# A change to a kernel

A Trainium2 kernel in raw Bass. Each change is traced through the code before it is run; then its result is given, and at the end why.

## The inputs

From the reference program:

~~~python
D_MODEL = 2048
BATCH = 1
SEQ = 256
DEPTH = 2
N_EVEN = (DEPTH + 1) // 2
N_ODD = DEPTH // 2
HEAD_DIM = 128
FOX_HEADS = (D_MODEL // 2) // HEAD_DIM
RET_HEADS = (D_MODEL // 2) // HEAD_DIM
FOX_WIDTH = FOX_HEADS * HEAD_DIM
RET_WIDTH = RET_HEADS * HEAD_DIM
Q_BLOCK = 128
RET_CHUNK = 128
S5_WIDTH = D_MODEL // 2
S5_GROUP = 16
S5_GROUPS = S5_WIDTH // S5_GROUP
S5_STATE = 64
CONV_WIDTH = D_MODEL // 2
CONV_K = 3
MEM_LEN = 256
XA_HEADS = 4
XA_HEAD_DIM = 128
XA_WIDTH = XA_HEADS * XA_HEAD_DIM
D_FF = 4 * D_MODEL
EVEN_IN = 3 * FOX_WIDTH + FOX_HEADS + 4 * RET_WIDTH
ODD_IN = S5_WIDTH + 3 * CONV_WIDTH
MIX_OUT = FOX_WIDTH + RET_WIDTH
EPS = 1e-6
ROPE_BASE = 10000.0
kernel_name = 'hybrid_fox_retnet_s5_shortconv_trunk'
F32 = jnp.float32
~~~

The reference program's inputs, by name, type and shape:

~~~text
x: float32 [1, 256, 2048]
mem: float32 [1, 256, 2048]
norm_mix: float32 [2, 2048]
norm_xattn: float32 [2, 2048]
norm_mlp: float32 [2, 2048]
norm_mem: float32 [2048]
norm_final: float32 [2048]
ab_w_in: float32 [1, 2048, 7176]
ab_b_forget: float32 [1, 8]
ab_w_out: float32 [1, 2048, 2048]
cd_w_in: float32 [1, 2048, 4096]
s5_a_re: float32 [1, 64, 64]
s5_a_im: float32 [1, 64, 64]
s5_b_re: float32 [1, 64, 64, 16]
s5_b_im: float32 [1, 64, 64, 16]
s5_c_re: float32 [1, 64, 16, 64]
s5_c_im: float32 [1, 64, 16, 64]
s5_d: float32 [1, 64, 16]
s5_log_step: float32 [1, 64, 64]
s5_w_glu: float32 [1, 1024, 1024]
conv_w: float32 [1, 3, 1024]
cd_w_out: float32 [1, 2048, 2048]
xa_wq: float32 [2, 2048, 512]
xa_wkv: float32 [2, 2048, 1024]
xa_wo: float32 [2, 512, 2048]
mlp_w1: float32 [2, 2048, 8192]
mlp_w2: float32 [2, 8192, 2048]
~~~

## The kernel

This version passes the check below. Parts that the changes do not touch are left out, as marked.

~~~python
from contextlib import ExitStack
import concourse.bass as bass
import numpy as np
from concourse import mybir
F32 = mybir.dt.float32
F32R = mybir.dt.float32r
BF16 = mybir.dt.bfloat16
I32 = mybir.dt.int32
ACT = mybir.ActivationFunctionType
ALU = mybir.AluOpType
AX = mybir.AxisListType
P = 128
D = 2048
L = 256
TOK = L // P
NB = 512
BLOCKS = D // NB
# ... lines 18 to 21 left out
RING = 4
# ... lines 23 to 30 left out
MIX, XAT, MLP, MEM = 0, 32, 64, 96
# ... lines 32 to 39 left out
    def bump(self, what, k=1):
        self.n[what] = self.n.get(what, 0) + k
        return self.at(what)
# ... lines 43 to 66 left out
def trunk(nc, x, mem, norm_mix, norm_xattn, norm_mlp, norm_mem, norm_final, ab_w_in, ab_b_forget,
# ... lines 68 to 71 left out
    with ctx:
        def sb(name, shape, dt=F32):
            return ctx.enter_context(nc.sbuf_tensor(name, shape, dt))
        def sem(name):
            return ctx.enter_context(nc.semaphore(name))
# ... lines 77 to 79 left out
        yt = [sb(f"yt_{n}", [P, 16, L], F32R) for n in ("hi", "lo")]
        raw = sb("raw", [P, RING, 4, NB])
        whi = sb("whi", [P, RING, 2, NB], F32R)
        wlo = sb("wlo", [P, RING, 2, NB], F32R)
        ident = sb("ident", [P, P])
        mask = sb("mask", [P, P])
        cs = sb("cs", [P, 2, TOK, HD // 2])
        gain = sb("gain", [P, 7 * 16 + 24])
# ... lines 88 to 103 left out
        memt = view(0, 4096, "p (t n) -> p t n", t=TOK)
# ... lines 105 to 150 left out
        wf2 = yt[0][:, 0, :].rearrange("p (k n) -> p k n", n=16)
# ... lines 152 to 170 left out
        CAb = [yt[n][:, 4 * b:4 * b + 4, :].rearrange("p k n -> p (k n)").bitcast(F32)
# ... lines 172 to 184 left out
        tp = ctx.enter_context(nc.psum_tensor("tp", [P, 2, NB], F32))
# ... lines 186 to 189 left out
        ca_d = nc.dram_tensor("ca_d", [P, Q, 2, 144], F32, kind="Internal").ap()
        k_d = nc.dram_tensor("k_d", [GC, G, 240], F32, kind="Internal").ap()
        u_d = nc.dram_tensor("u_d", [2, Q * GC, L], F32, kind="Internal").ap()
        r_d = nc.dram_tensor("r_d", [1, L], F32, kind="Internal").ap()
        kv_d = nc.dram_tensor("kv_d", [2, P, 1024], F32, kind="Internal").ap()
        t_d = nc.dram_tensor("t_d", [P, G, GW], F32, kind="Internal").ap()
# ... lines 196 to 201 stand in the diff
        lo_ready = sem("lo_ready")
        half_used = sem("half_used")
        acc_free = [sem(f"acc_free{p}") for p in range(2)]
        tp_full = sem("tp_full")
        tp_free = [sem(f"tp_free{b}") for b in range(2)]
        at_full = sem("at_full")
        at_free = [sem(f"at_free{b}") for b in range(2)]
        hi_put = sem("hi_put")
# ... lines 210 to 216 left out
        cst = {n: sem(f"ld_{n}") for n in ("id", "cst", "grow", "mrow", "mem", "x", "s5", "ff", "tri", "skip", "gf")}
# ... lines 218 to 220 left out
        mem_in = [sem(f"mem_in{b}") for b in range(BLOCKS)]
# ... lines 222 to 287 left out
        def tp_token(p):
            return tp_free[p.n["tp"] % 2], p.at("tp", 0, by=2) + 1
# ... lines 290 to 310 left out
        def _(sp):
            p = Place()
            p.n = {"half": 0, "unit": 0}
            def slab(i, src, first=False):
                if not first:
                    sp.wait_ge(lo_ready, p.at("half", 2 * i + 2 - 8))
                sp.dma_start(raw[:, i], src.rearrange("(k p) n -> p k n", p=P)).then_inc(raw_landed[i], 16)
            def load(kind, w, cols, order=(0, 1, 2, 3), row0=0, first=False, hook=None):
                for i in range(RING):
                    if kind == "query":
                        sp.wait_ge(lo_ready, p.at("half", 2 * i + 2 - 8))
                        for e, (hh, kh) in enumerate(Q_ORDER[2 * i:2 * i + 2]):
                            sp.dma_start(half_weights(raw, kind, 2 * i + e),
                                         w[kh * 1024:(kh + 1) * 1024, hh * P:(hh + 1) * P]
                                         .rearrange("(k p) n -> p k n", p=P)).then_inc(raw_landed[i], 16)
                        continue
                    if kind == "heads":
                        if not first:
                            sp.wait_ge(lo_ready, p.at("half", 2 * i + 2 - 8))
                        sp.dma_start(raw[:, i].rearrange("p a (b n) -> p (a b) n", b=2),
# ... lines 331 to 333 left out
                                     .rearrange("(k p) n -> p k n", p=P)).then_inc(raw_landed[i], 16)
# ... lines 335 to 337 left out
                    if kind == "mixed" and i < 2:
                        if not first:
                            sp.wait_ge(lo_ready, p.at("half", 2 * i + 2 - 8))
                        for b in range(2):
                            sp.dma_start(raw[:, i, 2 * b:2 * b + 2], w[i * 256:(i + 1) * 256, b * NB:(b + 1) * NB]
                                         .rearrange("(k p) n -> p k n", p=P)).then_inc(raw_landed[i], 16)
# ... lines 344 to 346 left out
                    elif kind == "pair":
                        c, r = cols[i % 2], (i // 2) * NB
                    elif kind == "seq":
# ... lines 350 to 354 left out
                    slab(i, w[rows, cc], first)
# ... lines 356 to 381 left out
            def mlp(layer, apart=()):
                def step(c, first=False, t0=None):
                    w1, w2 = mlp_w1[layer], mlp_w2[layer]
# ... lines 385 to 394 left out
                    step(r + 1)
                    p.leave(trips)
                for v, c in enumerate(apart):
                    step(c, t0=32 * v)
                step(CHUNKS - 1)
# ... lines 400 to 411 stand in the diff
                        .then_inc(cst["grow"], 16)
# ... lines 413 to 421 stand in the diff
                             (bfor[:, :], ab_b_forget[0:1, :].to_broadcast([P, 8]))):
                sp.dma_start(dst, src).then_inc(cst["cst"], 16)
            for b in range(BLOCKS):
                sp.dma_start(h[:, :, b * NB:(b + 1) * NB], x[0].rearrange("(t p) n -> p t n", p=P)[
                    :, :, b * NB:(b + 1) * NB]).then_inc(x_in[b], 16)
            load("full", xa_wkv[0], [NB])
            for n in range(2):
                load("full", xa_wkv[1], [n * NB])
# ... lines 430 to 480 left out
        def _(pe):
            p = Place()
            p.n = {"half": 0, "unit": 0, "block": 0, "tp": 0, "hid": 0}
            x_tok, y_tok = {}, {}
            def first_unit(src, tok, after):
                hi, lo = src
                for i, (blk, kt0, opens, closes) in enumerate(plan("full")):
                    w = i % RING
# ... lines 489 to 497 stand in the diff
                        pe.matmul(a, lo[:, kt0 + kk, c], whi[:, w, kk], start=False, stop=False)
                    pe.wait_ge(lo_ready, i + 1)
                    for a, kk, c in parts:
                        last = pe.matmul(a, hi[:, kt0 + kk, c], wlo[:, w, kk], start=False, stop=closes and kk == 1)
                    last.then_inc(half_used, 1)
# ... lines 503 to 506 left out
            def unit(kind, src, tok, after=None, order=(0, 1, 2, 3), kbase=0):
                hi, lo = src
                for i, (blk, kt0, opens, closes) in enumerate(plan(kind, order, kbase)):
# ... lines 510 to 513 left out
                    for kk in range(2):
                        if kt0 + kk in tok:
                            wait_tp_read(pe, tok.pop(kt0 + kk))
                        for t in range(TOK):
                            a = acc[:, 2 * par + t, :]
                            xh, xl = (s[:, kt0 + kk, t * P:(t + 1) * P] for s in (hi, lo))
                            w = i % RING
                            pe.matmul(a, xh, whi[:, w, kk], start=opens and kk == 0, stop=False)
                            pe.matmul(a, xh, wlo[:, w, kk], start=False, stop=False)
                            last = pe.matmul(a, xl, whi[:, w, kk], start=False, stop=closes and kk == 1)
# ... lines 524 to 529 left out
            def final_pair(tok):
                hi, lo = yt
                steps = plan("pair")
                def half(i, t):
                    blk, kt0, opens, closes = steps[i]
                    par = (p.n["block"] + blk) % 2
                    for kk in range(2):
                        a = acc[:, 2 * par + t, :]
                        xh, xl = (s[:, kt0 + kk, t * P:(t + 1) * P] for s in (hi, lo))
                        w = i % RING
                        pe.matmul(a, xh, whi[:, w, kk], start=opens and kk == 0, stop=False)
                        pe.matmul(a, xh, wlo[:, w, kk], start=False, stop=False)
                        last = pe.matmul(a, xl, whi[:, w, kk], start=False, stop=closes and kk == 1)
# ... lines 543 to 559 left out
            def open_tp():
                n = p.n["tp"]
                if n >= 2:
                    pe.wait_ge(tp_free[n % 2], p.at("tp", 0, by=2))
                return tp[:, n % 2, :]
            def close_tp(last):
                last.then_inc(tp_full, 1)
# ... lines 567 to 577 stand in the diff
                    for kk in range(2):
                        for t in range(TOK):
                            last = pe.transpose(bank[:, kk * L + t * P:kk * L + (t + 1) * P],
                                                src[:, t, (2 * b + kk) * P:(2 * b + kk + 1) * P], ident[:, :])
                    token = close_tp(last)
                    tokens.append(token)
                    if tok is not None:
                        tok[kt0 + 2 * b] = tok[kt0 + 2 * b + 1] = token
                return tokens
# ... lines 587 to 599 left out
            def fill(n):
                for _ in range(n):
                    mm(at[0:32, 0, 0:L], idle[:, 0:32], idle)
            pe.wait_ge(idle_set, 1)
            fill(2)
            pe.wait_ge(cst["id"], 16)
            pe.wait_ge(cst["mrow"], 16)
            close_tp(pe.transpose(open_tp()[:, 0:16], mrow[0:16, :], ident[0:16, 0:16]))
            def gain_rows():
# ... lines 609 to 619 stand in the diff
                bank = open_at()
                close_at(pe.transpose(bank[:, 0:96], s5row[0:96, :], ident[0:96, 0:96]))
                for r in range(2):
                    bank = open_at()
                    for t in range(4):
                        last = pe.transpose(bank[:, t * P:(t + 1) * P], craw[:, r, t, :], ident[:, :])
                    close_at(last)
            def s5_factors(v):
# ... lines 628 to 631 left out
                for t in range(2):
                    for r in range(2):
                        block = pb[:, r, 4 * t:4 * t + 4, :] if v == 2 else s5b[:, r, 8 * (2 * v + t):8 * (2 * v + t + 1), :]
                        last = pe.transpose(bank[:, (2 * t + r) * P:(2 * t + r + 1) * P],
                                            block.rearrange("p a b -> p (a b)"), ident[:, :])
# ... lines 637 to 657 left out
            for u in range(4):
                def after(i, u=u):
# ... lines 660 to 662 left out
                    if u == 0 and i in (0, 2, 4):
                        mem_block(1 + i // 2)
# ... lines 665 to 669 left out
                if u:
                    unit("full", yt, y_tok, after)
                else:
                    first_unit(yt, y_tok, after)
# ... lines 674 to 687 left out
            def forget_sums():
                pe.wait_ge(ff_log, 1)
                pe.wait_ge(cst["tri"], 16)
# ... lines 691 to 699 left out
            def ret_out(g, hh):
                b = hh % 2
                pe.wait_ge(at_free[decayed[hh][0]], decayed[hh][1])
                bank = open_tp()
                mm(bank[:, 0:P], pT[:, b, 0:P], vn[:, 0, hh * P:(hh + 1) * P])
                mm(bank[:, P:L], pT[:, b, P:L], vn[:, 0, hh * P:(hh + 1) * P], True, False)
                close_tp(mm(bank[:, P:L], pT[:, b, L:L + P], vn[:, 1, hh * P:(hh + 1) * P], False, True))
# ... lines 707 to 819 left out
            def attention_and_out(layer, first_after):
                turned = {}
                b0 = p.n["block"]
                def scores(hh):
                    if hh % 2:
                        pe.wait_ge(acc_free[(b0 + hh // 2) % 2], (b0 + hh // 2) // 2 + 1)
                    else:
                        pe.wait_ge(q_ready, 2 * layer + hh // 2 + 1)
# ... lines 828 to 879 left out
            def wide_unit(tok, after):
                n0, par_ = p.n["at"], p.n["block"] % 2
                banks = [at[:, (n0 + d) % 2, :] for d in range(2)] + [acc[:, 2 * par_ + d, :] for d in range(2)]
                for i in range(HALVES):
                    for kt in (2 * i, 2 * i + 1):
                        if kt in tok:
                            wait_tp_read(pe, tok.pop(kt))
# ... lines 887 to 908 left out
            def hidden_unit(tok, after):
                b0 = p.n["block"]
                for i in range(HALVES):
# ... lines 912 to 914 left out
                    for kt in range(k0, k0 + 8):
                        if kt in tok:
                            wait_tp_read(pe, tok.pop(kt))
# ... lines 918 to 936 left out
            def mlp(final, params=None, tables=None):
                apart = TAB_CHUNKS if tables else ()
                trips = CHUNKS - 2 - len(apart)
                def step(first, last, beside=None, t0=0):
# ... lines 941 to 961 left out
                    if last and final:
                        final_pair(y_tok)
                    else:
                        unit("pair", yt, y_tok, last_after if last else u_after(3))
                step(True, False, params)
                with pe.Fori(0, trips) as r:
                    p.enter(r, dict(STEP_RATES, his=0))
# ... lines 969 to 1010 left out
            def conv_steps(o, i):
# ... lines 1012 to 1015 left out
                if prev and prev[0] == "gb" and i == 1:
                    wait_freed(pe, p, 1)
                    transpose_block(onat, y_tok, 8 + 4 * prev[1])
# ... lines 1019 to 1033 left out
            def gated(b):
                pe.wait_ge(ssm_ready, b + 1)
                transpose_block(sg[:, :, b * NB:(b + 1) * NB], y_tok, 4 * b)
            unit("pair", yt, y_tok, lambda i: odd_after(8, i), kbase=8)
            unit("pair", yt, y_tok, conv_out, kbase=8)
            unit("seq", xt, x_tok, lambda i: gated(0) if i == 6 else None)
            unit("pair", yt, y_tok, lambda i: gated(1) if i == 1 else None)
# ... lines 1041 to 1045 left out
            unit("pair", yt, y_tok, last_out)
# ... lines 1047 to 1049 left out
        def _(act):
            p = Place()
            p.n = {"half": 0, "unit": 0, "block": 0, "tp": 0, "his": 0, "at": 0, "hid": 0}
            p.n.update({f"slab{b}": 0 for b in range(RING)})
            steps = [0]
            def link(ins):
                steps[0] += 1
                ins.then_inc(act_step, 1)
# ... lines 1058 to 1065 stand in the diff
                    act.wait_ge(half_used, p.at("half", i - RING + 1))
                act.activation(split_weights(whi, kind, i), half_weights(raw, kind, i), ACT.Copy)\
                   .then_inc(hi_ready, 1)
            def unit(kind="full", slot=None):
                for i in range(HALVES):
                    split(i, kind)
# ... lines 1072 to 1076 left out
            def scaled(dst, row, func=ACT.Copy, back=1, off=0):
                act.wait_ge(half_used, p.at("half", off))
                act.wait_ge(*((rstd_ready, row + 1) if row < 8 else (rstd8, 1)))
                par = parity(p, back)
                for t in range(TOK):
                    last = act.activation(dst[:, t, :], acc[:, 2 * par + t, :], func, scale=rstd[:, row, t:t + 1])
                last.then_inc(acc_free[par], 1)
            def hi_parts(dst, kt0, row=None, banks=(0, 1)):
                for b in banks:
                    act.wait_ge(tp_full, p.at("tp", 1))
                    bank = tp[:, p.n["tp"] % 2, :]
                    if row is None:
                        last = act.activation(dst[0][:, kt0 + 2 * b:kt0 + 2 * b + 2, :],
                                              bank.rearrange("p (k n) -> p k n", k=2), ACT.Copy)
                    else:
                        for kk in range(2):
                            kt = kt0 + 2 * b + kk
                            last = act.activation(dst[0][:, kt, :], bank[:, kk * L:(kk + 1) * L], ACT.Copy,
                                                  scale=gain[:, row + kt:row + kt + 1])
                    last.then_inc(hi_put, 1)
                    p.bump("his")
                    p.bump("tp")
            def copy_tp(dsts):
                for dst, w in dsts:
                    act.wait_ge(tp_full, p.at("tp", 1))
                    act.activation(dst, tp[:, p.n["tp"] % 2, 0:w], ACT.Copy).then_inc(tp_free[p.n["tp"] % 2], 1)
# ... lines 1103 to 1105 left out
            def squares(src, n):
# ... lines 1107 to 1109 left out
                for t in range(TOK):
                    last = act.activation(junk[:, t], src[:, t, n * NB:(n + 1) * NB], ACT.Square,
# ... lines 1112 to 1118 left out
                squares(h, n)
            def at_copy(copies):
                n = p.n["at"]
                act.wait_ge(at_full, n + 1)
                for dst, src in copies(at[:, n % 2, :]):
# ... lines 1124 to 1135 stand in the diff
                    for r in range(2):
                        at_copy(lambda bank: [(s5c[:, r].rearrange("p q c -> p (q c)"), bank)])
                if t == SIN_T:
                    act.wait_ge(s5_par, 1)
                    act.activation(par[:, par_of["sin"], :], par[:, par_of["th"], :], ACT.Sin)
                    act.activation(par[:, par_of["cos"], :], par[:, par_of["ph"], :], ACT.Sin).then_inc(s5_sin, 1)
            def s5_tables(t):
# ... lines 1143 to 1151 left out
                act.activation(ksb[:, 112:240], at[2 * 2 * GC:P, n % 2, 0:GW], ACT.Copy).then_inc(k_part, 1)
# ... lines 1153 to 1161 left out
            for u in range(4):
                def slot(i, u=u):
                    if u == 0 and i == 0:
                        hi_parts(yt, 0, MEM, (1,))
                    if u == 0 and i in (1, 4, 6):
                        hi_parts(yt, 2 * max(i, 2), MEM)
                    if u == 0 and i == 3:
                        for c0, w in ((0, 96), (112, 24)):
                            act.wait_ge(tp_full, p.at("tp", 1))
                            act.activation(gain[:, c0:c0 + w], tp[:, p.n["tp"] % 2, 0:w], ACT.Copy)\
                               .then_inc(tp_free[p.n["tp"] % 2], 1)
                            p.bump("tp")
                    if u == 0 and i in (2, 4, 5, 6):
                        squares(memt, (2, 4, 5, 6).index(i))
# ... lines 1176 to 1179 left out
                    if u in (1, 3) and i == 5:
                        if u == 1:
                            copy_tp([(flat(kvk[:, 2 * b:2 * b + 2, :]), 2 * L) for b in range(2)])
                        else:
                            act.wait_ge(tp_full, p.at("tp", 2))
# ... lines 1185 to 1189 left out
                    if i == 7:
                        if u == 0:
                            for b in range(2):
                                act.wait_ge(tp_free[b], gains_put[b])
                        hi_parts(xt, 4 * u, MIX)
                        if u == 3:
                            n = p.n["tp"]
                            act.wait_ge(tp_free[(n - 4) % 2], (n - 4) // 2 + 1)
                            act.wait_ge(tp_free[(n - 3) % 2], (n - 3) // 2 + 1)
                            act.dma_start(kv_d[0], kst).then_inc(kv_out, 16)
                unit("full", slot)
            def softmax_exp(causal, scale=None, row=None):
                n, m = p.n["at"], p.bump("sm") - 1
                act.wait_ge(sm_max, m + 1)
                for t in range(TOK):
                    c = slice(t * P, t * P + (t + 1) * P) if causal else slice(t * L, (t + 1) * L)
                    last = act.activation(pr[:, m % 2, c], (pr[:, m % 2] if causal else at[:, n % 2])[:, c], ACT.Exp,
                                          scale=scale if row is None else rstd[:, row, t:t + 1],
# ... lines 1208 to 1212 left out
            def hi_head(kt):
                act.wait_ge(tp_full, p.at("tp", 1))
                act.activation(yt[0][:, kt, :], tp[:, p.n["tp"] % 2, 0:L], ACT.Copy).then_inc(hi_put, 1)
                p.bump("his")
                p.bump("tp")
            def fox_slots(g, i):
# ... lines 1219 to 1222 left out
                elif i == 7:
# ... lines 1224 to 1226 left out
                elif i == 8:
                    hi_head(4 * g + 1)
                    copy_turned(2, L + P)
                elif i == 9:
# ... lines 1231 to 1235 left out
            def even_slots(e, i):
                prev = E_UNITS[e - 1] if e else None
                if e == 0 and i == 3:
                    act.wait_ge(half_used, p.at("half"))
                    act.wait_ge(cst["ff"], 16)
                    act.activation(wf2[:, :, 0:8], wff[:, :, 0:8], ACT.Copy).then_inc(ff_hi, 1)
# ... lines 1242 to 1291 left out
            def ro_copy(hh):
                act.wait_ge(tp_full, p.at("tp", 1))
                b = p.n["tp"] % 2
                act.activation(ro[:, :, hh * P:(hh + 1) * P], tp[:, b, 0:L].rearrange("p (t n) -> p t n", t=TOK),
                               ACT.Copy).then_inc(tp_free[b], 1)
# ... lines 1297 to 1443 left out
            def odd_slots(o, i):
# ... lines 1445 to 1458 left out
                if prev and prev[0] == "gb" and i == 5:
                    for b in range(2):
                        act.wait_ge(gb_prod, 2 * prev[1] + b + 1)
                        act.activation(yt[0][:, 8 + 4 * prev[1] + 2 * b:8 + 4 * prev[1] + 2 * b + 2, :],
                                       cv[:, 2 * b:2 * b + 2, :], ACT.Copy).then_inc(hi_put, 1)
# ... lines 1464 to 1502 left out
            def last_slots(i):
# ... lines 1504 to 1507 left out
                if i in (3, 5):
                    hi_parts(xt, 0 if i == 3 else 4, XAT + 16)
            unit("pair", last_slots)
            def xq1_first(i):
                if i == 1:
                    h_squares(2, 2)
                if i in (2, 3):
                    hi_parts(xt, 8 + 4 * (i - 2), XAT + 16)
# ... lines 1516 to 1522 left out
            for t in range(TOK):
# ... lines 1524 to 1535 left out
                act.activation(hb, hb, ACT.Copy, scale=rstd[:, 7, t:t + 1]).then_inc(fin_act, 1)
# ... lines 1537 to 1539 left out
        def _(dve):
            dve.memset(idle[:, :], 0.0).then_inc(idle_set, 1)
            p = Place()
            p.n = {"half": 0, "unit": 0, "block": 0, "tp": 0, "his": 0, "at": 0, "hid": 0}
# ... lines 1544 to 1548 left out
            def unit(kind="full", slot=None, ahead=None):
                for i in range(HALVES):
                    if ahead:
                        ahead(i)
                    dve.wait_ge(hi_ready, p.at("half", i + 1))
                    dve.tensor_tensor(split_weights(wlo, kind, i), half_weights(raw, kind, i),
                                      split_weights(whi, kind, i).bitcast(F32), ALU.subtract).then_inc(lo_ready, 1)
# ... lines 1556 to 1560 left out
            def lo_parts(dst, kt0, row=None, src=None, banks=(0, 1)):
                for b in banks:
                    dve.wait_ge(hi_put, p.at("his", 1))
                    bk = p.n["tp"] % 2
                    kt = kt0 + 2 * b
                    if row is None:
                        v = tp[:, bk, :].rearrange("p (k n) -> p k n", k=2) if src is None else src[:, 2 * b:2 * b + 2, :]
                        last = dve.tensor_tensor(dst[1][:, kt:kt + 2, :], v, dst[0][:, kt:kt + 2, :].bitcast(F32),
                                                 ALU.subtract)
                    else:
                        for kk in range(2):
                            last = dve.scalar_tensor_tensor(
                                out=dst[1][:, kt + kk, :], in0=tp[:, bk, kk * L:(kk + 1) * L],
                                scalar=gain[:, row + kt + kk:row + kt + kk + 1],
                                in1=dst[0][:, kt + kk, :].bitcast(F32), op0=ALU.mult, op1=ALU.subtract)
                    last.then_inc(tp_free[bk], 1)
                    p.bump("his")
                    p.bump("tp")
            def add_block(n, blk_back, off, row=None):
                dve.wait_ge(half_used, p.at("half", off))
                par_ = parity(p, blk_back)
                for t in range(TOK):
                    hb = h[:, t, n * NB:(n + 1) * NB]
                    if row is None:
                        last = dve.tensor_tensor(hb, acc[:, 2 * par_ + t, :], hb, ALU.add)
                    else:
                        last = dve.scalar_tensor_tensor(out=hb, in0=acc[:, 2 * par_ + t, :],
                                                        scalar=rstd[:, row, t:t + 1], in1=hb,
# ... lines 1589 to 1597 left out
                ms, sd, r, e = (nrm[:, k, at_:at_ + w] for k in range(4))
                link(dve.reciprocal(r, sd))
                link(dve.tensor_tensor(e, r, r, ALU.mult))
                link(dve.scalar_tensor_tensor(out=e, in0=e, scalar=-0.5, in1=ms, op0=ALU.mult, op1=ALU.mult))
                return dve.scalar_tensor_tensor(out=dst, in0=e, scalar=1.5, in1=r, op0=ALU.add, op1=ALU.mult)
            def rms(m, count):
# ... lines 1604 to 1609 stand in the diff
                    p.bump("at", 3)
                if t == SIN_T - 1:
                    dve.wait_ge(s5_lam, 1)
                    dve.reciprocal(par[:, par_of["t2"], :], par[:, par_of["t1"], :]).then_inc(s5_inv, 1)
            def re_tables(t):
# ... lines 1615 to 1645 left out
                elif part == 1:
# ... lines 1647 to 1652 left out
                elif part == 2:
# ... lines 1654 to 1661 left out
            for u in range(4):
                def slot(i, u=u):
                    if u == 0 and i == 0:
                        lo_parts(yt, 0, MEM, banks=(1,))
                    if u == 0 and i in (1, 4, 6):
                        lo_parts(yt, 2 * max(i, 2), MEM)
# ... lines 1668 to 1675 left out
                    if i == 7:
                        if u == 0:
                            for b in range(2):
                                dve.wait_ge(tp_free[b], gains_put[b])
                        lo_parts(xt, 4 * u, MIX)
                unit("full", slot)
            def softmax_max(causal, scale=None, row=None, ahead=0):
                n, m = p.n["at"] + ahead, p.bump("sm") - 1
                dve.wait_ge(at_full, n + 1)
                if causal:
                    if m % 4 == 0:
                        dve.wait_ge(fb_ready, m // 4 + 1)
                    for t in range(TOK):
                        c = slice(t * P, t * P + (t + 1) * P)
                        last = dve.tensor_tensor_reduce(pr[:, m % 2, c], at[:, n % 2, c], fbias[m // 4][:, m % 4, c],
                                                        1.0, -3.0e38, ALU.add, ALU.max,
                                                        smx[:, m % 2, 2, t:t + 1])
                    last.then_inc(at_free[n % 2], 1)
                    dve.wait_ge(at_free[n % 2], n // 2 + 1)
                else:
                    for t in range(TOK):
                        c = slice(t * L, (t + 1) * L)
                        last = dve.tensor_reduce(smx[:, m % 2, 2, t:t + 1], at[:, n % 2, c], AX.X, ALU.max)
                    link(last)
                if row is None:
                    dve.tensor_scalar(smx[:, m % 2, 0, :], smx[:, m % 2, 2, :], -scale, None, ALU.mult)\
                       .then_inc(sm_max, 1)
                else:
                    dve.tensor_tensor(smx[:, m % 2, 0, :], smx[:, m % 2, 2, :], rstd[:, row, :], ALU.mult)\
                       .then_inc(sm_max, 1)
# ... lines 1706 to 1715 left out
            def lo_head(kt, turned=1):
                p.bump("tp", turned)
                dve.wait_ge(hi_put, p.at("his", 1))
                b = p.n["tp"] % 2
                dve.tensor_tensor(yt[1][:, kt, :], tp[:, b, 0:L], yt[0][:, kt, :].bitcast(F32), ALU.subtract)\
                   .then_inc(tp_free[b], 1)
# ... lines 1722 to 1739 left out
            def ro_stats(hh):
                n = p.n["tp"]
                dve.wait_ge(tp_free[n % 2], n // 2 + 1)
# ... lines 1743 to 1751 left out
            def even_slots(e, i):
                prev = E_UNITS[e - 1] if e else None
                two_back = E_UNITS[e - 2] if e >= 2 else None
                if e == 0 and i == 4:
# ... lines 1756 to 1758 left out
                    dve.wait_ge(cst["id"], 16)
                    dve.tensor_tensor(twin[:, :], ident[0:16, 0:8], ident[0:16, 8:16], ALU.add).then_inc(ff_split, 1)
# ... lines 1761 to 1771 left out
                if e == 1 and i == 4:
# ... lines 1773 to 1775 left out
                    dve.wait_ge(cst["cst"], 48)
# ... lines 1777 to 1807 left out
                if two_back and two_back[0] == "rg" and i == 4:
                    lo_parts(yt, 8 + 4 * two_back[1])
# ... lines 1810 to 1838 left out
            def pair_slots(i, row, by=None):
# ... lines 1840 to 1843 left out
                if i == 4:
                    lo_parts(xt, 8, row)
                if i == 6:
                    lo_parts(xt, 12, row)
            def attention_and_out(layer, first, m, mlp_row):
                def query_slots(i):
                    first(i)
                    if i == 6:
                        dve.wait_ge(rstd_ready, m + 1)
                        for row, f in ((9 + layer, SCALE), (11 + layer, -SCALE)):
                            last = dve.tensor_scalar(rstd[:, row, :], rstd[:, m, :], f, None, ALU.mult)
                        link(last)
# ... lines 1856 to 1865 stand in the diff
                        lo_head(0)
                        softmax_norm(False)
                    if i == 2:
                        lo_head(1)
                        softmax_max(False, row=11 + layer)
# ... lines 1871 to 1881 left out
            def mlp(layer, m, next_row, final, params=None, tables=None):
                n_wide = p.n["at"]
                p.bump("at", 2)
                def hidden_sum(hh, wide=False):
# ... lines 1886 to 1891 left out
                    if wide and hh == 2:
                        dve.wait_ge(wide_done, 1 + 2 * layer)
# ... lines 1894 to 1900 left out
                def hidden_lo(j, kt0):
                    dve.wait_ge(hid_sq, p.at("hid", 1))
                    k = kt0 + 2 * j
                    dve.tensor_tensor(yt[1][:, k:k + 2, :], hid[:, 2 * j:2 * j + 2, :],
                                      yt[0][:, k:k + 2, :].bitcast(F32), ALU.subtract).then_inc(hid_ready, 1)
# ... lines 1906 to 1908 left out
                def step(first, last, beside=None, t0=0):
                    def slot_of(u):
                        def slot(i):
                            if u in (1, 2):
# ... lines 1913 to 1916 left out
                                elif i < 4:
# ... lines 1918 to 1920 left out
                            if u == 0 and first:
                                if i == 1:
                                    lo_parts(xt, 4, MLP + 16 * layer)
                                pair_slots(i, MLP + 16 * layer)
                                if i == 6:
                                    mean_square(m)
                                if i == 7:
                                    rms(m, root_count(m))
                                    dve.wait_ge(rstd_ready, m + 1)
                                    link(dve.tensor_tensor(rstd[:, 13 + layer, :], rstd[:, m, :], rstd[:, m, :],
                                                           ALU.mult))
                            elif u == 0:
                                if i == 1:
                                    add_block(2, 2, -2, 13 + layer)
                                if i == 3:
                                    add_block(3, 1, 0, 13 + layer)
                            if u == 3:
                                if i == 1:
                                    add_block(0, 2, -2, 13 + layer)
                                if i == 3:
                                    add_block(1, 1, 0, 13 + layer)
# ... lines 1942 to 1968 left out
            def convolve(g):
                n = p.n["tp"]
                for b in range(2):
                    dve.wait_ge(tp_free[(n + b) % 2], (n + b) // 2 + 1)
# ... lines 1973 to 1989 left out
            def advance(now, before, re, im, shape):
                t1, t2 = (v[:, 0:2 * shape[0] * Q].rearrange("p (r n q) -> p r n q", r=2, q=Q) for v in rc)
                first = mark(dve.tensor_tensor(t1, before, re, ALU.mult))
# ... lines 1993 to 2050 left out
            def odd_slots(o, i):
# ... lines 2052 to 2081 left out
                if prev and prev[0] == "gb" and i == 4:
                    n = p.n["tp"]
                    for b in range(2):
                        dve.wait_ge(tp_full, n + b + 1)
# ... lines 2086 to 2142 left out
            dve.wait_ge(cst["gf"], 16)
# ... lines 2144 to 2160 left out
        def _(pool):
# ... lines 2162 to 2175 left out
            pool.dma_start(trit[:, :], tri).then_inc(cst["tri"], 16)
            pool.wait_ge(tp_full, 3 + 2 * BLOCKS)
            pool.wait_ge(ssq_ready, BLOCKS)
            pool.dma_start(wff, ab_w_in[0][:, 3 * FW:3 * FW + P].rearrange("(k p) n -> p k n", p=P))\
                .then_inc(cst["ff"], 16)
# ... lines 2181 to 2222 left out
            def fox_bias(g):
# ... lines 2224 to 2226 left out
                pool.wait_ge(cst["cst"], 48)
# ... lines 2228 to 2236 left out
            for v, src in enumerate((s5_a_re, s5_a_im, s5_log_step)):
                pool.dma_start(s5row[32 * v:32 * v + 32, :].rearrange("q (s p) -> q s p", s=2),
                               src[0].rearrange("(s q) p -> q s p", s=2)).then_inc(cst["s5"], 16)
            for r, src in enumerate((s5_b_re, s5_b_im)):
                for s in range(2):
                    pool.dma_start(s5b[64 * s:64 * s + 64, r], src[0].rearrange(
                        "(s q) p c -> s p q c", s=2)[s]).then_inc(cst["s5"], 16)
            for r, src in enumerate((s5_c_re, s5_c_im)):
                v = src[0].rearrange("(s t q) c p -> t s (q c) p", s=2, t=4)
                for t in range(4):
                    ins = pool.dma_start(craw[:, r, t, :].rearrange("p (s k) -> p s k", s=2),
                                         v[t].rearrange("s m p -> m s p"))
                    ins.then_inc(cst["s5"], 16)
            wait_block(4 + 14 + 4 + 2)
            for q in range(2):
                for t in range(2):
                    pool.dma_start(skip[2 * GC * q + GC * t:2 * GC * q + GC * (t + 1)], s5_d.rearrange(
                        "a (s k q) c -> q s a k c", s=2, q=2)[q, t].to_broadcast([GC, 16, GC]))\
                        .then_inc(cst["skip"], 16)
# ... lines 2256 to 2339 left out
            for k in range(16):
                b, q0 = k % 2, 2 * k
                if k == 0:
# ... lines 2343 to 2347 left out
                    pool.wait_ge(cst["skip"], 64)
# ... lines 2349 to 2395 left out
            for n in range(2):
                pool.memset(yt[n][:, 0:8, :].bitcast(F32), 0.0).then_inc(ca_zero, 1)
# ... lines 2398 to 2406 left out
            pool.dma_start(gfin, norm_final.rearrange("(a n) -> a n", a=1).to_broadcast([P, D]))\
                .then_inc(cst["gf"], 16)
            pool.wait_ge(cst["gf"], 16)
# ... lines 2410 to 2420 left out
    half = HD // 2
# ... lines 2422 to 2446 left out
~~~

## The check

Each version is built for the chip and then run in the instruction-level simulator with its race detector on. The run must end, and the outputs must be finite and agree with the reference within bounds. A version can fail by a data race, a semaphore race, a deadlock, NaN or inf, wrong values, a read of memory that it has not written, or a refusal by the build. The simulator fills memory that was never written with NaN and refuses most reads of bytes that still belong to an earlier tile. The race detector takes semaphore waits and drains, with what follows from them, as order. Queue order serves between TensorE's matmuls and transposes, except in the row-tile case below; on another engine it does not order a compute instruction's write after an earlier compute instruction's read, whatever the distance. It also counts as data races, when nothing orders them, two engines on one PSUM bank and 32-partition quadrant, reads included; two matmuls from different row tiles of one tiling mode into one bank and quadrant; and two Pool instructions in which different Q7 cores both read or both write the same 16 partitions, the cores being counted from each operand's start partition. A wait on an engine's compute instruction covers its earlier compute instructions. Most reads of SBUF or PSUM bytes last written under another tensor's name are refused, padding included.

## Change 1, to the kernel above

~~~diff
--- before.py
+++ after.py
@@ -196,6 +196,7 @@
         c_d = nc.dram_tensor("c_d", [8, L], F32, kind="Internal").ap()
         y_d = nc.dram_tensor("y_d", [2, L, Q * GC], F32, kind="Internal").ap()
         raw_first, mem_first, idle_set = sem("raw_first"), sem("mem_first"), sem("idle_set")
+        first_hi = sem("first_hi")
         tail_done, tail_add, tail_sq = sem("tail_done"), sem("tail_add"), sem("tail_sq")
         raw_landed = [sem(f"raw_landed{s}") for s in range(RING)]
         hi_ready = sem("hi_ready")
@@ -400,12 +401,18 @@
             def load_mem(b):
                 sp.dma_start(memt[:, :, b * NB:(b + 1) * NB], mem[0].rearrange("(t p) n -> p t n", p=P)[
                     :, :, b * NB:(b + 1) * NB]).then_inc(mem_in[b], 16)
-            sp.dma_start(ident[:, :], eye).then_inc(cst["id"], 16)
+            def half_slab(i, e, done):
+                r0 = i * NB + e * L
+                sp.dma_start(raw[:, i, 2 * e:2 * e + 2], xa_wkv[0][r0:r0 + L, 0:NB]
+                             .rearrange("(k p) n -> p k n", p=P)).then_inc(done, 16)
             for e in range(2):
                 sp.dma_start(memt[:, :, e * L:(e + 1) * L], mem[0].rearrange("(t p) n -> p t n", p=P)[
                     :, :, e * L:(e + 1) * L]).then_inc(mem_in[0] if e else mem_first, 16)
-                sp.dma_start(raw[:, 0, 2 * e:2 * e + 2], xa_wkv[0][e * L:(e + 1) * L, 0:NB]
-                             .rearrange("(k p) n -> p k n", p=P)).then_inc(raw_landed[0] if e else raw_first, 16)
+                if e:
+                    half_slab(0, 1, raw_landed[0])
+                else:
+                    for kk in range(2):
+                        sp.dma_start(raw[:, 0, kk], xa_wkv[0][kk * P:(kk + 1) * P, 0:NB]).then_inc(raw_first, 16)
             def small_loads():
                 for r0, src in ((MIX, norm_mix), (XAT, norm_xattn), (MLP, norm_mlp)):
                     sp.dma_start(grow[r0:r0 + 32, :], src.rearrange("l (k p) -> (l k) p", p=P))\
@@ -413,9 +420,12 @@
                 sp.dma_start(crow[0:24, :], conv_w[0].rearrange("s (k p) -> (s k) p", p=P)).then_inc(cst["grow"], 16)
             for i in range(1, RING):
                 load_mem(i)
-                slab(i, xa_wkv[0][i * NB:(i + 1) * NB, 0:NB], True)
                 if i == 1:
+                    for e in range(2):
+                        half_slab(1, e, raw_landed[1])
                     small_loads()
+                else:
+                    slab(i, xa_wkv[0][i * NB:(i + 1) * NB, 0:NB], True)
             p.bump("half", 8)
             p.bump("unit")
             for dst, src in ((mask[:, :], causal), (cs[:, :, :, :], rope.rearrange("p (a t n) -> p a t n", a=2, t=TOK)),
@@ -489,9 +499,14 @@
                     parts = [(acc[:, 2 * blk + t, :], kk, slice(t * P, (t + 1) * P))
                              for kk in range(2) for t in range(TOK)]
                     pe.wait_ge(hi_put, i + 1)
-                    pe.wait_ge(hi_ready, i + 1)
+                    if i:
+                        pe.wait_ge(hi_ready, i + 1)
                     for a, kk, c in parts:
+                        if not i and c.start == 0:
+                            pe.wait_ge(*((hi_ready, 1) if kk else (first_hi, 1)))
                         pe.matmul(a, hi[:, kt0 + kk, c], whi[:, w, kk], start=opens and kk == 0, stop=False)
+                    if not i:
+                        mem_half(0, 1)
                     for kk in range(2):
                         wait_tp_read(pe, tok.pop(kt0 + kk))
                     for a, kk, c in parts:
@@ -567,11 +582,9 @@
                 token = tp_token(p)
                 p.bump("tp")
                 return token
-            def transpose_block(src, tok=None, kt0=0, landed=None, fills=0):
+            def transpose_block(src, tok=None, kt0=0, landed=None):
                 tokens = []
                 for b in range(2):
-                    if b == 1:
-                        fill(fills)
                     if landed:
                         pe.wait_ge(landed[b], 16)
                     bank = open_tp()
@@ -609,11 +622,19 @@
                 pe.wait_ge(cst["grow"], 64)
                 close_tp(pe.transpose(open_tp()[:, 0:96], grow[0:96, :], ident[0:96, 0:96]))
                 close_tp(pe.transpose(open_tp()[:, 0:24], crow[0:24, :], ident[0:24, 0:24]))
+            def mem_half(b, half):
+                pe.wait_ge(mem_in[b] if half else mem_first, 16)
+                bank = open_tp()
+                for kk in range(2):
+                    for t in range(TOK):
+                        c = b * NB + (2 * half + kk) * P
+                        last = pe.transpose(bank[:, kk * L + t * P:kk * L + (t + 1) * P], memt[:, t, c:c + P], ident[:, :])
+                y_tok[4 * b + 2 * half] = y_tok[4 * b + 2 * half + 1] = close_tp(last)
             def mem_block(b):
-                transpose_block(memt[:, :, b * NB:(b + 1) * NB], y_tok, 4 * b,
-                                (mem_in[b] if b else mem_first, mem_in[b]), 2 if b == 0 else 0)
+                transpose_block(memt[:, :, b * NB:(b + 1) * NB], y_tok, 4 * b, (mem_in[b], mem_in[b]))
             fill(2)
-            mem_block(0)
+            mem_half(0, 0)
+            fill(2)
             kv_tok = []
             def s5_rows():
                 pe.wait_ge(cst["s5"], 16 * 15)
@@ -1058,8 +1079,8 @@
                 act.wait_ge(act_step, steps[0])
             def split(i, kind):
                 if p.n["unit"] == 0 and i == 0:
-                    act.wait_ge(raw_first, 16)
-                elif i % 2 == 0 or (p.n["unit"] == 0 and i == 1):
+                    return
+                elif i % 2 == 0 or (p.n["unit"] == 0 and i in (1, 3)):
                     loads = p.bump(f"slab{i // 2}", 2 if kind == "query" or kind == "mixed" and i < 4 else 1)
                     act.wait_ge(raw_landed[i // 2], loads * 16)
                 if p.n["half"] + i >= RING or p.reg is not None:
@@ -1124,12 +1145,15 @@
                     last = act.activation(dst, src, ACT.Copy)
                 last.then_inc(at_free[n % 2], 1)
                 p.bump("at")
+            act.dma_start(ident[:, :], eye).then_inc(cst["id"], 16)
             act.dma_start(mrow[0:16, :], norm_mem.rearrange("(k p) -> k p", p=P)).then_inc(cst["mrow"], 16)
             act.wait_ge(tp_full, 1)
             act.activation(gain[:, MEM:MEM + 16], tp[:, 0, 0:16], ACT.Copy).then_inc(tp_free[0], 1)
-            p.bump("tp")
-            act.wait_ge(tp_free[0], 1)
-            hi_parts(yt, 0, MEM, (0,))
+            p.bump("tp", 2)
+            p.bump("his")
+            for kk in range(2):
+                act.wait_ge(raw_first, 16 * (kk + 1))
+                act.activation(whi[:, 0, kk], raw[:, 0, kk], ACT.Copy).then_inc(hi_ready if kk else first_hi, 1)
             def s5_params(t):
                 if t == ROWS_T + 3:
                     at_copy(lambda bank: [(par[:, 0:3, :].rearrange("p k q -> p (k q)"), bank[:, 0:96])])
@@ -1604,6 +1628,11 @@
                 inverse_root(rstd[:, m, :], 2, count).then_inc(rstd_ready, 1)
             dve.wait_ge(tp_free[0], 1)
             p.bump("tp")
+            dve.wait_ge(tp_full, 2)
+            for kk in range(2):
+                last = dve.tensor_scalar(yt[0][:, kk, :], tp[:, 1, kk * L:(kk + 1) * L],
+                                         gain[:, MEM + kk:MEM + kk + 1], None, ALU.mult)
+            last.then_inc(hi_put, 1)
             lo_parts(yt, 0, MEM, banks=(0,))
             def s5_params(t):
                 if t == 0:
@@ -1856,10 +1885,10 @@
                     if i == 7:
                         softmax_max(False, row=11 + layer)
                         softmax_norm(False)
-                        softmax_max(False, row=11 + layer)
                 unit("query", query_slots)
                 def slot(i):
                     if i == 0:
+                        softmax_max(False, row=11 + layer)
                         softmax_norm(False)
                     if i == 1:
                         softmax_max(False, row=11 + layer)
~~~

### Trace

1. Hunks in order.
- A semaphore `first_hi` is added.
- SP: `ident` leaves this queue. `half_slab` is new. Slab 0's first half becomes two DMAs (`raw[:, 0, 0]` and `raw[:, 0, 1]`), both on `raw_first`. Slab 1 becomes two DMAs, both on `raw_landed[1]`.
- PE `first_unit`: at i = 0 it waits on `first_hi` and `hi_ready`, and calls `mem_half(0, 1)` after the hi·hi matmuls.
- PE `transpose_block` loses `fills`. `mem_half` is new. The prologue runs `fill(2)`, `mem_half(0, 0)`, `fill(2)`.
- ACT `split` returns at unit 0, i = 0, and also waits at i = 3.
- ACT prologue: issues the `ident` DMA, no longer runs `hi_parts(yt, 0, MEM, (0,))`, and splits half 0 by kk.
- DVE prologue: writes `yt[0][:, 0:2]` from tp bank 1 and increments `hi_put`.
- DVE attention: one `softmax_max` moves from query slot 7 to slot 0 of the next unit.

2. `ident`. ACT issues `act.dma_start(ident[:, :], eye).then_inc(cst["id"], 16)`, the only printed increment of that semaphore. PE has `pe.wait_ge(cst["id"], 16)` before its first transpose, and DVE waits on it before `twin`. The wait equals the whole total, and ACT may issue DMAs. This closes.

3. `raw_first`. SP runs, for kk = 0 and 1, `sp.dma_start(raw[:, 0, kk], ...).then_inc(raw_first, 16)`. No wait stands between the two, so both are in flight together and the final value is 32. ACT runs `act.wait_ge(raw_first, 16 * (kk + 1))`: 16 before it reads `raw[:, 0, 0]`, then 32 before `raw[:, 0, 1]`.

Can the wait for 16 be met by anything other than DMA 0? The Trainium skill's DMA page says a DMA's 16 comes as separate +1 writes from up to 16 SDMA engines that finish independently. It also says that with two DMAs in flight on one semaphore, a wait for the first 16 can pass before the first has fully landed, because the second's early completions fill the count.

With numbers: engines 0 to 11 finish DMA 0, giving 12. Four of them also finish DMA 1, giving 16. ACT starts while the partitions served by engines 12 to 15 are not yet written.

Queue order does not help, since completion is not FIFO per issuing engine. Does anything earlier in ACT order DMA 0? Before this, ACT waits only on `tp_full` 1. That follows PE's transpose of `mrow`, which depends on `cst["id"]` and `cst["mrow"]`, not on `raw`. So the wait at 16 can be met by different increments.

The old code gave each in-flight half its own semaphore (`raw_landed[0] if e else raw_first`).

4. `raw_landed[1]`. SP issues `half_slab(1, e, raw_landed[1])` for e = 0 and 1 back to back, so the total is 32. In ACT unit 0:
- i = 1: `slab0` becomes 1, and the wait is for 16 on `raw_landed[0]`. Only `half_slab(0, 1, ...)` has been issued on it, so this one is sound.
- i = 2: `slab1` becomes 1, and the wait is for 16 on `raw_landed[1]`, with both halves possibly in flight.
- i = 3: `slab1` becomes 2, and the wait is for 32, the full total.
- i = 4: `slab2` becomes 1, and the wait is for 16, with one DMA.

So i = 2 has the same partial wait, and ACT could read `raw[:, 1, 0:2]` too early. At the next full unit the count is 3, so the wait is for 48, and SP has posted 32 + 16 = 48. The bookkeeping agrees; only the intermediate wait is ambiguous.

5. Do other waits in the printed code sit at a partial value of concurrent DMAs? `grow` has four loads and a wait of 64. `cst` has three and a wait of 48. `s5` has 3 + 4 + 8 = 15 and a wait of 16·15. `skip` has four and a wait of 64. Query halves bump the count by 2 before waiting. The partial wait is therefore new with this change.

6. `hi_ready` and `first_hi`. ACT increments `first_hi` at kk = 0 and `hi_ready` at kk = 1, so `hi_ready` is 1 after half 0; `split(0)` adds nothing and half 1 makes it 2. PE at i = 0 visits parts (kk0,t0), (kk0,t1), (kk1,t0), (kk1,t1), and `c.start == 0` fires once per kk: `first_hi` 1, then `hi_ready` 1. DVE's `wlo` for half 0 waits for `hi_ready` 1, which also covers ACT's earlier copy. These counts hold.

7. tp banks. n = 0 is the `mrow` transpose (bank 0), n = 1 is `mem_half(0, 0)` (bank 1), and n = 2 is `mem_half(0, 1)` (bank 0, waiting `tp_free[0]` ≥ 1, which ACT's gain copy gives). DVE waits for `tp_free[0]` 1 (so `gain` is written) and `tp_full` 2, then reads bank 1. `tensor_scalar` has one PSUM input, an SBUF scalar and an SBUF output, which is legal. `lo_parts` waits for `hi_put` 1, DVE's own increment, which covers both writes; it reads bank 1 and increments `tp_free[1]`. ACT's `bump("tp", 2)` and `bump("his")` leave it at n = 2, matching bank 0.

8. `hi_put` now has two incrementing engines. Can ACT's second increment come before DVE's first? ACT's `hi_parts(yt, 0, MEM, (1,))` waits for `tp_full` 3. PE posts that only after the i = 0 hi·hi matmuls, which follow `pe.wait_ge(hi_put, i + 1)` = 1. The order is fixed, with no cycle: DVE needs `tp_full` 2 only, and ACT's half-0 split needs only DMAs. `mem_half(0, 1)` waits for `mem_in[0]` 16 (one DMA), and `mem_first` has one. The y tokens for kt 0 and 1 are set before `tok.pop`.

9. The moved `softmax_max`. The call order stays max, norm, max, norm, so `m` and `n` advance as before. It now comes after query unit half 7 and, if the slot follows the split, after half 0 of the next unit, which needs ACT's `hi_ready`. A cycle would need ACT to wait for that `sm_max` before splitting half 0. ACT's attention slots are left out, so this stays undecided and is given little weight.

10. Weighing. The certain defect is the wait at 16 on `raw_first`, met at the start of the kernel, with its twin on `raw_landed[1]` at i = 2. Each is a wait that either of two unordered DMAs can help to meet, so a semaphore race is the expected report. An unordered read of `raw[:, 0, 0]` would be the same fault reported as a data race, so that ranks second. A deadlock from step 9 ranks far below. The forecast is that the check stops this version on a semaphore race.

Verdict before the run: it fails with a semaphore race (chance of passing: 8 in 100).

### Result

The version failed with a semaphore race.

~~~text
SemaphoreRace: Activation (I-12146) waits for semaphore $100 raw_first >= 16, which can be met by SP (I-53) (incremented it to 16) and also by SP (I-54) (incremented it to 32): on hardware the wait may pass after either.
~~~

## Trying a fix

Step 3 found it: I-53 and I-54 are SP's two `raw[:, 0, kk]` loads, both on `raw_first`, $100, and Activation's I-12146 waits for 16 of 32. Step 4's wait on `raw_landed[1]` is the same slip. Each early load needs its own semaphore.

~~~diff
--- before.py
+++ after.py
@@ -197,5 +197,5 @@
         y_d = nc.dram_tensor("y_d", [2, L, Q * GC], F32, kind="Internal").ap()
         raw_first, mem_first, idle_set = sem("raw_first"), sem("mem_first"), sem("idle_set")
-        first_hi = sem("first_hi")
+        first_hi, raw_next, slab1_first = sem("first_hi"), sem("raw_next"), sem("slab1_first")
         tail_done, tail_add, tail_sq = sem("tail_done"), sem("tail_add"), sem("tail_sq")
         raw_landed = [sem(f"raw_landed{s}") for s in range(RING)]
@@ -413,5 +413,6 @@
                 else:
                     for kk in range(2):
-                        sp.dma_start(raw[:, 0, kk], xa_wkv[0][kk * P:(kk + 1) * P, 0:NB]).then_inc(raw_first, 16)
+                        sp.dma_start(raw[:, 0, kk], xa_wkv[0][kk * P:(kk + 1) * P, 0:NB])\
+                          .then_inc(raw_next if kk else raw_first, 16)
             def small_loads():
                 for r0, src in ((MIX, norm_mix), (XAT, norm_xattn), (MLP, norm_mlp)):
@@ -423,5 +424,5 @@
                 if i == 1:
                     for e in range(2):
-                        half_slab(1, e, raw_landed[1])
+                        half_slab(1, e, raw_landed[1] if e else slab1_first)
                     small_loads()
                 else:
@@ -1081,4 +1082,6 @@
                 if p.n["unit"] == 0 and i == 0:
                     return
+                elif p.n["unit"] == 0 and i == 2:
+                    act.wait_ge(slab1_first, 16)
                 elif i % 2 == 0 or (p.n["unit"] == 0 and i in (1, 3)):
                     loads = p.bump(f"slab{i // 2}", 2 if kind == "query" or kind == "mixed" and i < 4 else 1)
@@ -1153,5 +1156,5 @@
             p.bump("his")
             for kk in range(2):
-                act.wait_ge(raw_first, 16 * (kk + 1))
+                act.wait_ge(raw_next if kk else raw_first, 16)
                 act.activation(whi[:, 0, kk], raw[:, 0, kk], ACT.Copy).then_inc(hi_ready if kk else first_hi, 1)
             def s5_params(t):
~~~

Every early load now has a semaphore of its own, and each wait for 16 asks for that load's whole total. At i = 3 `slab1` becomes 1, matching the one load left on `raw_landed[1]`; the next full unit waits for 32 and gets 32. Two more semaphores are taken, a small risk. The moved `softmax_max` may still hide a deadlock with left-out Activation slots, which is the main doubt. Chance of passing: 84 in 100.

The patched version passed the check.

The run confirms that the reported race is gone; the patched version was not run on a chip. The patch cures the fault and gives up neither the early starts nor any other part of the change, at the price of two semaphores. The `slab1_first` hunk was not tested alone, so the run does not prove that the check needed it. The doubt over the moved `softmax_max` rested on left-out slots, and no deadlock showed.

## Why change 1 failed

The deciding rule is on the Trainium skill's DMA page: where a wait is for part of the total, use one semaphore per in-flight slot, since only the full count of all increments shows that the data has landed. Before the change, each half of slab 0 had its own semaphore, and slab 1 was one DMA. A chip could read stale data here: the page reports stale partitions measured on trn2 from this arithmetic.

The trace in hindsight. Step 3 decided it. Step 4 found the twin on `raw_landed[1]`; the message does not show it, and the patched version no longer has it.

Step 8 has two false statements that leave its conclusion standing. "DVE needs `tp_full` 2 only": DVE first runs `dve.wait_ge(tp_free[0], 1)`. "ACT's half-0 split needs only DMAs": ACT first runs `act.wait_ge(tp_full, 1)`, as step 3 itself notes.

Step 9 rested on left-out ACT slots. The patched version leaves the moved `softmax_max` as it was and passes, so the doubt over deadlock there is settled for the simulator.

To carry over. When a change splits one load into several DMAs so that a consumer can start early, check whether they share a semaphore; a wait for part of the total then needs a semaphore per DMA in flight, or an issuer that starts the later DMA only after that wait or after the earlier DMA has landed.
